# Mixer: small per-head statistics tiles moved into one shared tile, and the squares scratch taken from the common work pool

A Trainium2 kernel in Tile, reviewed for correctness before it was run.

## The reference

~~~python
import jax, jax.numpy as jnp
from jax import lax
import numpy as np
import math
D_MODEL = 1024
BATCH = 1
SEQ = 256
DEPTH = 2
CHUNK = 64
EPS = 1e-6
N_A = DEPTH // 2
N_B = DEPTH - N_A
A_CHUNK = 128
A_DFF = 2 * D_MODEL
A_GROUPS = 8
A_GROUP_DIM = A_DFF // A_GROUPS
B_HEADS = 16
B_HEAD_DIM = D_MODEL // B_HEADS
N_LEFT_CHUNKS = 8
BAND = (N_LEFT_CHUNKS + 1) * CHUNK
MAX_REL = 256
ATTN_SCALE = B_HEAD_DIM ** -0.5
NEG_INF = -1e30
FFN_HIDDEN = -(-8 * D_MODEL // (3 * 256)) * 256
def _rms_norm(x, g):
    xf = x.astype(jnp.float32)
    y = xf * lax.rsqrt(jnp.mean(xf * xf, axis=-1, keepdims=True) + EPS)
    return (y * g.astype(jnp.float32)).astype(x.dtype)
def _spatial_mask():
    pos = jnp.arange(A_CHUNK) // CHUNK
    return pos[:, None] >= pos[None, :]
def _gmlp_mixer(x, g_norm, w_in, g_sgu, w_s, b_s, w_out):
    b, s, _ = x.shape
    h = _rms_norm(x, g_norm)
    z = jax.nn.gelu(h @ w_in, approximate=False)
    u, v = jnp.split(z, 2, axis=-1)
    v = _rms_norm(v, g_sgu)
    v = v.reshape(b, s // A_CHUNK, A_CHUNK, A_GROUPS, A_GROUP_DIM)
    w = w_s * _spatial_mask().astype(w_s.dtype)[None]
    v = jnp.einsum('gij,bnjgc->bnigc', w, v) + b_s.T[None, None, :, :, None]
    v = v.reshape(b, s, A_DFF)
    return (u * v) @ w_out
def _swiglu_ffn(x, g_norm, w_gate_up, w_down):
    h = _rms_norm(x, g_norm)
    gate, up = jnp.split(h @ w_gate_up, 2, axis=-1)
    return (jax.nn.silu(gate) * up) @ w_down
def _shared_kv(x, g_norm, w_kv):
    b, s, _ = x.shape
    h = _rms_norm(x, g_norm)
    k, v = jnp.split(h @ w_kv, 2, axis=-1)
    k = k.reshape(b, s, B_HEADS, B_HEAD_DIM)
    v = v.reshape(b, s, B_HEADS, B_HEAD_DIM)
    pad = ((0, 0), (N_LEFT_CHUNKS * CHUNK, 0), (0, 0), (0, 0))
    return jnp.pad(k, pad), jnp.pad(v, pad)
def _rel_index():
    qi = jnp.arange(CHUNK)[:, None]
    kj = jnp.arange(BAND)[None, :] - N_LEFT_CHUNKS * CHUNK
    return jnp.clip(qi - kj, -MAX_REL, MAX_REL) + MAX_REL
def _chunked_relbias_attention(x, g_norm, w_q, rel_table, w_o, k_pad, v_pad):
    b, s, _ = x.shape
    n_chunks = s // CHUNK
    q = (_rms_norm(x, g_norm) @ w_q).reshape(b, n_chunks, CHUNK, B_HEADS, B_HEAD_DIM)
    q = jnp.moveaxis(q, 1, 0)
    bias = rel_table[:, _rel_index()].astype(jnp.float32)
    key_offset = jnp.arange(BAND) - N_LEFT_CHUNKS * CHUNK
    def attend(args):
        c, q_c = args
        k_c = lax.dynamic_slice_in_dim(k_pad, c * CHUNK, BAND, axis=1)
        v_c = lax.dynamic_slice_in_dim(v_pad, c * CHUNK, BAND, axis=1)
        sc = jnp.einsum('bqhd,bkhd->bhqk', q_c, k_c).astype(jnp.float32) * ATTN_SCALE + bias
        valid = (c * CHUNK + key_offset) >= 0
        sc = jnp.where(valid, sc, NEG_INF)
        p = jax.nn.softmax(sc, axis=-1).astype(v_c.dtype)
        return jnp.einsum('bhqk,bkhd->bqhd', p, v_c)
    o = lax.map(attend, (jnp.arange(n_chunks), q))
    o = jnp.moveaxis(o, 0, 1).reshape(b, s, D_MODEL)
    return o @ w_o
def _normal(key, shape, scale):
    return jax.random.normal(key, shape, jnp.float32) * scale
def first_inputs(seed: int = 0) -> dict:
    key = jax.random.key(seed)
    ks = jax.random.split(key, 18)
    return {
        "x": _normal(ks[0], (BATCH, SEQ, D_MODEL), 1.0),
        "a_norm": 1.0 + _normal(ks[1], (N_A, D_MODEL), 0.02),
        "a_w_in": _normal(ks[2], (N_A, D_MODEL, 2 * A_DFF), D_MODEL ** -0.5),
        "a_sgu_norm": 1.0 + _normal(ks[3], (N_A, A_DFF), 0.02),
        "a_w_spatial": _normal(ks[4], (N_A, A_GROUPS, A_CHUNK, A_CHUNK), A_CHUNK ** -0.5),
        "a_b_spatial": 1.0 + _normal(ks[5], (N_A, A_GROUPS, A_CHUNK), 0.1),
        "a_w_out": _normal(ks[6], (N_A, A_DFF, D_MODEL), A_DFF ** -0.5),
        "kv_norm": 1.0 + _normal(ks[7], (D_MODEL,), 0.02),
        "w_kv": _normal(ks[8], (D_MODEL, 2 * D_MODEL), D_MODEL ** -0.5),
        "b_norm": 1.0 + _normal(ks[9], (N_B, D_MODEL), 0.02),
        "b_w_q": _normal(ks[10], (N_B, D_MODEL, D_MODEL), D_MODEL ** -0.5),
        "b_rel_bias": _normal(ks[11], (N_B, B_HEADS, 2 * MAX_REL + 1), 0.1),
        "b_w_o": _normal(ks[12], (N_B, D_MODEL, D_MODEL), D_MODEL ** -0.5),
        "ffn_norm": 1.0 + _normal(ks[13], (DEPTH, D_MODEL), 0.02),
        "ffn_w_gate_up": _normal(ks[14], (DEPTH, D_MODEL, 2 * FFN_HIDDEN), D_MODEL ** -0.5),
        "ffn_w_down": _normal(ks[15], (DEPTH, FFN_HIDDEN, D_MODEL), FFN_HIDDEN ** -0.5),
        "final_norm": 1.0 + _normal(ks[16], (D_MODEL,), 0.02),
    }
def first_block(x, a_norm, a_w_in, a_sgu_norm, a_w_spatial, a_b_spatial, a_w_out,
              kv_norm, w_kv, b_norm, b_w_q, b_rel_bias, b_w_o,
              ffn_norm, ffn_w_gate_up, ffn_w_down, final_norm):
    k_pad = v_pad = None
    for layer in range(DEPTH):
        if layer < N_A:
            i = layer
            x = x + _gmlp_mixer(x, a_norm[i], a_w_in[i], a_sgu_norm[i],
                                a_w_spatial[i], a_b_spatial[i], a_w_out[i])
        else:
            if layer == N_A:
                k_pad, v_pad = _shared_kv(x, kv_norm, w_kv)
            i = layer - N_A
            x = x + _chunked_relbias_attention(x, b_norm[i], b_w_q[i], b_rel_bias[i],
                                               b_w_o[i], k_pad, v_pad)
        x = x + _swiglu_ffn(x, ffn_norm[layer], ffn_w_gate_up[layer], ffn_w_down[layer])
    return _rms_norm(x, final_norm)
CONV_CH = D_MODEL // 4
CONV_WIDTH = 31
MOBA_HEADS = 4
MOBA_HEAD_DIM = D_MODEL // 16
MOBA_WIDTH = MOBA_HEADS * MOBA_HEAD_DIM
MOBA_BLOCK = 256
MOBA_TOPK = 3
MOBA_Q_CHUNK = 64
GLA_HEADS = 4
GLA_WIDTH = D_MODEL // 2
GLA_DV = GLA_WIDTH // GLA_HEADS
GLA_DK = GLA_DV // 2
GLA_GATE_RANK = 16
GLA_TAU = 16.0
GLA_CHUNK = 32
MIX_WIDTH = CONV_CH + MOBA_WIDTH + GLA_WIDTH
D_FF = 2816
FFN_CONV_WIDTH = 3
NORM_EPS = 1e-6
NEG_INF_2 = -1e30
COL_A = 2 * CONV_CH
COL_B = 3 * MOBA_WIDTH
COL_C_Q = GLA_HEADS * GLA_DK
COL_C_K = GLA_HEADS * GLA_DK
COL_C_V = GLA_WIDTH
COL_C_G = GLA_GATE_RANK
COL_C_R = GLA_WIDTH
COL_C = COL_C_Q + COL_C_K + COL_C_V + COL_C_G + COL_C_R
IN_COLS = COL_A + COL_B + COL_C
def rms_norm(x, g, eps=NORM_EPS):
    xf = x.astype(jnp.float32)
    y = xf * lax.rsqrt(jnp.mean(xf * xf, axis=-1, keepdims=True) + eps)
    return (y * g.astype(jnp.float32)).astype(x.dtype)
def head_rms_norm(x, g, n_heads):
    B, S, W = x.shape
    xf = x.astype(jnp.float32).reshape(B, S, n_heads, W // n_heads)
    y = xf * lax.rsqrt(jnp.mean(xf * xf, axis=-1, keepdims=True) + NORM_EPS)
    return (y.reshape(B, S, W) * g.astype(jnp.float32)).astype(x.dtype)
def layer_norm(x, g, b, eps=1e-5):
    xf = x.astype(jnp.float32)
    mu = jnp.mean(xf, axis=-1, keepdims=True)
    var = jnp.mean(jnp.square(xf - mu), axis=-1, keepdims=True)
    y = (xf - mu) * lax.rsqrt(var + eps)
    return (y * g.astype(jnp.float32) + b.astype(jnp.float32)).astype(x.dtype)
def causal_depthwise_conv(x, w, b):
    W = w.shape[0]
    y = lax.conv_general_dilated(
        x, w[:, None, :].astype(x.dtype), window_strides=(1,), padding=[(W - 1, 0)],
        dimension_numbers=("NWC", "WIO", "NWC"), feature_group_count=x.shape[-1])
    return y + b.astype(x.dtype)
def conformer_conv(a_val, a_gate, conv_w, conv_b, ln_g, ln_b):
    h = a_val * jax.nn.sigmoid(a_gate)
    h = causal_depthwise_conv(h, conv_w, conv_b)
    h = layer_norm(h, ln_g, ln_b)
    return jax.nn.silu(h)
def moba_attention(q, k, v):
    B, S, H, dh = q.shape
    s_pad = ((S + MOBA_BLOCK - 1) // MOBA_BLOCK) * MOBA_BLOCK
    pad = [(0, 0), (0, s_pad - S), (0, 0), (0, 0)]
    qp = jnp.pad(q, pad).transpose(0, 2, 1, 3)
    kp = jnp.pad(k, pad).transpose(0, 2, 1, 3)
    vp = jnp.pad(v, pad).transpose(0, 2, 1, 3)
    nb = s_pad // MOBA_BLOCK
    topk = min(MOBA_TOPK, nb)
    kb = kp.reshape(B, H, nb, MOBA_BLOCK, dh)
    vb = vp.reshape(B, H, nb, MOBA_BLOCK, dh)
    k_mean = jnp.mean(kb.astype(jnp.float32), axis=3)
    nq = s_pad // MOBA_Q_CHUNK
    q_chunks = qp.reshape(B, H, nq, MOBA_Q_CHUNK, dh).transpose(2, 0, 1, 3, 4)
    scale = 1.0 / math.sqrt(dh)
    chunks_per_block = MOBA_BLOCK // MOBA_Q_CHUNK
    gather_blocks = jax.vmap(jax.vmap(lambda t, i: t[i]))
    def one_chunk(args):
        c, qc = args
        own = c // chunks_per_block
        q_pos = c * MOBA_Q_CHUNK + jnp.arange(MOBA_Q_CHUNK)
        gate = jnp.einsum("bhqd,bhnd->bhqn", qc.astype(jnp.float32), k_mean)
        gate = jnp.where(jnp.arange(nb) < own, gate, NEG_INF_2)
        _, idx = lax.top_k(gate, topk)
        valid = idx < own
        ks = gather_blocks(kb, idx)
        vs = gather_blocks(vb, idx)
        l_sel = jnp.einsum("bhqd,bhqtkd->bhqtk", qc, ks).astype(jnp.float32) * scale
        l_sel = jnp.where(valid[..., None], l_sel, NEG_INF_2).reshape(B, H, MOBA_Q_CHUNK, topk * MOBA_BLOCK)
        k_own = lax.dynamic_index_in_dim(kb, own, axis=2, keepdims=False)
        v_own = lax.dynamic_index_in_dim(vb, own, axis=2, keepdims=False)
        k_pos = own * MOBA_BLOCK + jnp.arange(MOBA_BLOCK)
        l_own = jnp.einsum("bhqd,bhkd->bhqk", qc, k_own).astype(jnp.float32) * scale
        l_own = jnp.where(k_pos[None, :] <= q_pos[:, None], l_own, NEG_INF_2)
        p = jax.nn.softmax(jnp.concatenate([l_sel, l_own], axis=-1), axis=-1)
        p_sel = p[..., : topk * MOBA_BLOCK].reshape(B, H, MOBA_Q_CHUNK, topk, MOBA_BLOCK).astype(vs.dtype)
        p_own = p[..., topk * MOBA_BLOCK:].astype(v_own.dtype)
        return (jnp.einsum("bhqtk,bhqtkd->bhqd", p_sel, vs)
                + jnp.einsum("bhqk,bhkd->bhqd", p_own, v_own))
    out = lax.map(one_chunk, (jnp.arange(nq), q_chunks))
    out = out.transpose(1, 0, 3, 2, 4).reshape(B, s_pad, H, dh)
    return out[:, :S].astype(q.dtype)
def gla_chunked(q, k, v, log_a):
    B, S, H, DK = q.shape
    DV = v.shape[-1]
    C = GLA_CHUNK
    nc = S // C
    def to_chunks(t):
        return t.astype(jnp.float32).reshape(B, nc, C, H, t.shape[-1]).transpose(0, 3, 1, 2, 4)
    qc, kc, vc, gc = to_chunks(q), to_chunks(k), to_chunks(v), to_chunks(log_a)
    G = jnp.cumsum(gc, axis=3)
    gamma = G[:, :, :, -1:, :]
    qg = qc * jnp.exp(G)
    kg = kc * jnp.exp(-G)
    kd = kc * jnp.exp(gamma - G)
    tril = jnp.tril(jnp.ones((C, C), dtype=bool))
    attn = jnp.where(tril, jnp.einsum("bhnid,bhnjd->bhnij", qg, kg), 0.0)
    o_intra = jnp.einsum("bhnij,bhnje->bhnie", attn, vc)
    d_state = jnp.einsum("bhnjd,bhnje->bhnde", kd, vc)
    decay = jnp.exp(gamma[:, :, :, 0, :])
    def step(state, inp):
        d, ds = inp
        return d[..., None] * state + ds, state
    _, s_prev = lax.scan(step, jnp.zeros((B, H, DK, DV), jnp.float32),
                         (jnp.moveaxis(decay, 2, 0), jnp.moveaxis(d_state, 2, 0)))
    s_prev = jnp.moveaxis(s_prev, 0, 2)
    o = o_intra + jnp.einsum("bhnid,bhnde->bhnie", qg, s_prev)
    return o.transpose(0, 2, 3, 1, 4).reshape(B, S, H, DV).astype(v.dtype)
def second_inputs(seed: int = 0) -> dict:
    key = jax.random.key(seed)
    ks = jax.random.split(key, 20)
    f32 = jnp.float32
    n = lambda k, shape, s: jax.random.normal(k, shape, f32) * s
    return {
        "x": n(ks[0], (BATCH, SEQ, D_MODEL), 1.0),
        "norm_mix_g": 1.0 + n(ks[1], (DEPTH, D_MODEL), 0.05),
        "w_in": n(ks[2], (DEPTH, D_MODEL, IN_COLS), D_MODEL ** -0.5),
        "conv_w": n(ks[3], (DEPTH, CONV_WIDTH, CONV_CH), CONV_WIDTH ** -0.5),
        "conv_b": n(ks[4], (DEPTH, CONV_CH), 0.02),
        "conv_ln_g": 1.0 + n(ks[5], (DEPTH, CONV_CH), 0.05),
        "conv_ln_b": n(ks[6], (DEPTH, CONV_CH), 0.02),
        "moba_out_g": 1.0 + n(ks[7], (DEPTH, MOBA_WIDTH), 0.05),
        "gla_gate_w": n(ks[8], (DEPTH, GLA_GATE_RANK, GLA_HEADS * GLA_DK), GLA_GATE_RANK ** -0.5),
        "gla_gate_b": n(ks[9], (DEPTH, GLA_HEADS * GLA_DK), 0.1),
        "gla_out_g": 1.0 + n(ks[10], (DEPTH, GLA_WIDTH), 0.05),
        "w_out": n(ks[11], (DEPTH, MIX_WIDTH, D_MODEL), MIX_WIDTH ** -0.5),
        "norm_ffn_g": 1.0 + n(ks[12], (DEPTH, D_MODEL), 0.05),
        "ffn_w_up": n(ks[13], (DEPTH, D_MODEL, 2 * D_FF), D_MODEL ** -0.5),
        "ffn_conv_w": n(ks[14], (DEPTH, FFN_CONV_WIDTH, 2 * D_FF), FFN_CONV_WIDTH ** -0.5),
        "ffn_conv_b": n(ks[15], (DEPTH, 2 * D_FF), 0.02),
        "ffn_w_down": n(ks[16], (DEPTH, D_FF, D_MODEL), D_FF ** -0.5),
        "final_g": 1.0 + n(ks[17], (D_MODEL,), 0.05),
    }
def second_block(x, norm_mix_g, w_in, conv_w, conv_b, conv_ln_g, conv_ln_b, moba_out_g,
              gla_gate_w, gla_gate_b, gla_out_g, w_out, norm_ffn_g, ffn_w_up, ffn_conv_w,
              ffn_conv_b, ffn_w_down, final_g):
    B, S, _ = x.shape
    o1 = COL_A
    o2 = o1 + COL_B
    o3 = o2 + COL_C_Q
    o4 = o3 + COL_C_K
    o5 = o4 + COL_C_V
    o6 = o5 + COL_C_G
    for l in range(DEPTH):
        h = rms_norm(x, norm_mix_g[l])
        p = h @ w_in[l].astype(h.dtype)
        y_a = conformer_conv(p[..., :CONV_CH], p[..., CONV_CH:o1],
                             conv_w[l], conv_b[l], conv_ln_g[l], conv_ln_b[l])
        qkv = p[..., o1:o2].reshape(B, S, 3, MOBA_HEADS, MOBA_HEAD_DIM)
        y_b = moba_attention(qkv[:, :, 0], qkv[:, :, 1], qkv[:, :, 2]).reshape(B, S, MOBA_WIDTH)
        y_b = head_rms_norm(y_b, moba_out_g[l], MOBA_HEADS)
        q_c = p[..., o2:o3].reshape(B, S, GLA_HEADS, GLA_DK) * (GLA_DK ** -0.5)
        k_c = p[..., o3:o4].reshape(B, S, GLA_HEADS, GLA_DK)
        v_c = p[..., o4:o5].reshape(B, S, GLA_HEADS, GLA_DV)
        gate_logit = (p[..., o5:o6] @ gla_gate_w[l].astype(p.dtype)).astype(jnp.float32) \
            + gla_gate_b[l].astype(jnp.float32)
        log_a = (jax.nn.log_sigmoid(gate_logit) / GLA_TAU).reshape(B, S, GLA_HEADS, GLA_DK)
        y_c = gla_chunked(q_c, k_c, v_c, log_a).reshape(B, S, GLA_WIDTH)
        y_c = head_rms_norm(y_c, gla_out_g[l], GLA_HEADS) * jax.nn.silu(p[..., o6:])
        y = jnp.concatenate([y_a, y_b, y_c], axis=-1) @ w_out[l].astype(x.dtype)
        x = x + y
        h = rms_norm(x, norm_ffn_g[l])
        u = causal_depthwise_conv(h @ ffn_w_up[l].astype(h.dtype), ffn_conv_w[l], ffn_conv_b[l])
        x = x + (jax.nn.silu(u[..., :D_FF]) * u[..., D_FF:]) @ ffn_w_down[l].astype(x.dtype)
    return rms_norm(x, final_g)
def setup_inputs(seed=0):
    out = dict(first_inputs(seed))
    for name, value in second_inputs(seed + 1).items():
        if name != "x":
            out[name + "_2"] = value
    return out
def reference(
    x, a_norm, a_w_in, a_sgu_norm, a_w_spatial, a_b_spatial, a_w_out, kv_norm, w_kv, b_norm,
    b_w_q, b_rel_bias, b_w_o, ffn_norm, ffn_w_gate_up, ffn_w_down, final_norm, norm_mix_g_2,
    w_in_2, conv_w_2, conv_b_2, conv_ln_g_2, conv_ln_b_2, moba_out_g_2, gla_gate_w_2,
    gla_gate_b_2, gla_out_g_2, w_out_2, norm_ffn_g_2, ffn_w_up_2, ffn_conv_w_2, ffn_conv_b_2,
    ffn_w_down_2, final_g_2,
):
    x = first_block(
        x, a_norm, a_w_in, a_sgu_norm, a_w_spatial, a_b_spatial, a_w_out, kv_norm, w_kv, b_norm,
        b_w_q, b_rel_bias, b_w_o, ffn_norm, ffn_w_gate_up, ffn_w_down, final_norm,
    )
    return second_block(
        x, norm_mix_g_2, w_in_2, conv_w_2, conv_b_2, conv_ln_g_2, conv_ln_b_2, moba_out_g_2,
        gla_gate_w_2, gla_gate_b_2, gla_out_g_2, w_out_2, norm_ffn_g_2, ffn_w_up_2,
        ffn_conv_w_2, ffn_conv_b_2, ffn_w_down_2, final_g_2,
    )
_drawn_inputs = setup_inputs
def setup_inputs(seed=0):
    import zlib
    import numpy as np
    out = dict(_drawn_inputs(seed))
    spreads = {}
    factors = {'a_sgu_norm': 4.077,
     'kv_norm': 6.094,
     'b_norm': 8.0,
     'b_rel_bias': 3.802,
     'conv_b_2': 2.864,
     'conv_ln_b_2': 6.536,
     'ffn_conv_b_2': 3.083}
    for name, (base, spread) in spreads.items():
        noise = np.random.default_rng([zlib.crc32(name.encode()), seed]).standard_normal(out[name].shape)
        drawn = base * np.exp(spread * noise) if base else spread * noise
        out[name] = __import__('jax').numpy.asarray(drawn.astype(out[name].dtype))
    for name, factor in factors.items():
        out[name] = (out[name] * factor).astype(out[name].dtype)
    return out
~~~

## The kernel before

This version passed the check below.

Parts that the change does not touch are left out, as marked.

~~~python
from contextlib import ExitStack
import concourse.bass as bass
import concourse.tile as tile
from concourse import mybir
from concourse._compat import with_exitstack
from concourse.masks import make_identity
F32 = mybir.dt.float32
F32R = mybir.dt.float32r
U32 = mybir.dt.uint32
AF = mybir.ActivationFunctionType
ALU = mybir.AluOpType
AX = mybir.AxisListType
P = 128
S = 256
D = 1024
KD = D // P
FH = 2816
NPAIR = FH // P
NEG = -1.0e30
LOOK = 8
NBIG = 12
RAW = 3
DEFER = 4
WARM = 10
MID = (21, 23, 23)
TAPS = (1, 5, 0, 5, 2, 4, 7, 3, 2, 4)
JOBS = (14, 14, 18, 23, 23, 25, 25, 28, 28, 31, 32, 36, 39, 39, 39, 40, 42, 42, 42, 44, 39, 40)
LAST = (0, 512, 768, 1024)
HALF = 576
C_FCV = 0
C_CV = C_FCV + 2 * 44 * 4
NPRM = C_CV + 2 * 2 * 34
K_TRI, K_AFT, K_CAUS, NCST = 0, 128, 256, 512
class Stream:
# ... lines 35 to 51 left out
    def dma(self, parts=1, between=None):
# ... lines 53 to 56 left out
        t = self.raw_pool.tile([P, 2048], F32, tag="raw", name="raw")
# ... lines 58 to 66 left out
    def _hi(self):
# ... lines 68 to 80 left out
        hi = p.tile([P, 1024], F32R, tag=a, name=a, bufs=n)
        lo = p.tile([P, 1024], F32R, tag=b, name=b, bufs=n)
# ... lines 83 to 123 left out
class Net:
    def __init__(self, ctx, tc, a, out, units):
# ... lines 126 to 128 left out
        self.cst = en(tc.tile_pool(name="cst", bufs=1))
        self.cst.tile([P, 32], F32, name="pad")
        self.raw_pool = en(tc.tile_pool(name="raw", bufs=RAW))
        self.wpool = en(tc.tile_pool(name="w", bufs=LOOK))
        self.hpool = en(tc.tile_pool(name="h", bufs=4))
        self.work = en(tc.tile_pool(name="work", bufs=2))
        self.small = en(tc.tile_pool(name="small", bufs=8))
        self.small.tile([P, 48], F32, tag="pad", name="pad", bufs=1)
        self.psum = en(tc.tile_pool(name="psum", bufs=8, space=bass.MemoryType.PSUM))
        en(tc.manual_schedule(engines={mybir.EngineType.SP}))
        self.ws = Stream(nc, self.raw_pool, self.wpool, units)
        self.x = [self.cst.tile([P, D], F32, name=f"x{t}") for t in range(2)]
        self.acc = None
        self.own = {}
    def gain(self, *srcs):
        g = self.work.tile([P, D], F32, tag="gain", name="gain", bufs=2)
# ... lines 145 to 152 left out
    def mm(self, shape, name="mm"):
        return self.psum.tile(shape, F32, tag="mm", name=name, bufs=8)
# ... lines 155 to 158 left out
    def squares(self, t, h, ss, src=None):
        sq = self.work.tile([P, 512], F32, tag="sq", name="sq", bufs=1)
        self.nc.scalar.activation(
            sq, (self.x[t] if src is None else src)[:, h * 512 : (h + 1) * 512], AF.Square, scale=1.0 / 32.0,
            accum_out=ss[:, h : h + 1],
        )
    def rstd_of(self, ss):
        ms = self.small.tile([P, 1], F32, tag="ms", name="ms")
        self.nc.gpsimd.tensor_scalar(ms, ss[:, 0:1], 1e-6, None, op0=ALU.add)
        self.nc.gpsimd.tensor_scalar(ms, ss[:, 1:2], ms, None, op0=ALU.add)
        r = self.small.tile([P, 1], F32, tag="rs", name="rs")
# ... lines 170 to 175 left out
    def new_ss(self):
        return self.small.tile([P, 2], F32, tag="ss", name="ss")
    def scaled(self, t, r, g, out=None):
        y = out if out is not None else self.work.tile([P, D], F32, tag="hn", name="hn", bufs=2)
# ... lines 180 to 185 left out
    def new_hT(self):
        return tuple(
            self.hpool.tile([P, KD, S], F32R, tag="hT", name=n) for n in ("hTh", "hTl")
# ... lines 189 to 243 left out
    def add_twice(self, t, ss, g, mid=None):
        nc = self.nc
        s2 = self.new_ss()
        xs = self.work.tile([P, D], F32, tag="hn", name="xs", bufs=2)
# ... lines 248 to 255 left out
        v = self.small.tile([P, 8], F32, tag="tw", name="tw", bufs=2)
# ... lines 257 to 306 left out
    def begin(self):
        nc, a = self.nc, self.a
        nc.scalar.preload_act_table_set("gelu_and_others")
        gc = self.cst.tile([P, 64], F32, name="gc")[:, :KD]
# ... lines 311 to 318 left out
        self.prm = self.cst.tile([P, 512], F32, name="prm")[:, :NPRM]
        self.k = self.cst.tile([P, NCST], F32, name="k")
        self.ident = self.cst.tile([P, P], F32, name="ident")
        make_identity(nc, self.ident)
        self.mhalf = self.cst.tile([P, 64], F32, name="mhalf")[:, :8]
# ... lines 324 to 330 left out
        ys = [self.work.tile([P, KD, P], F32, tag="hn", name="hn", bufs=2) for t in range(2)]
# ... lines 332 to 353 left out
    def gmlp(self, start, hT, half_in, warm, rest, rstd):
        nc = self.nc
        with self.tc.tile_pool(name="gm", bufs=1) as pool:
            v = [pool.tile([P, 2048], F32, name=f"v{t}") for t in range(2)]
            ssv = [pool.tile([P, 64], F32, name=f"ssv{t}")[:, :4] for t in range(2)]
            wsT = pool.tile([P, 8, P], F32, name="wsT")
            gs = self.a["a_sgu_norm"]
            def vcols(c, t, ps):
                cs = slice(c * 512, (c + 1) * 512)
                nc.scalar.activation(v[t][:, cs], ps, AF.Gelu, scale=rstd[t])
                sq = self.work.tile([P, 512], F32, tag="sq", name="sq", bufs=1)
                nc.scalar.activation(sq, v[t][:, cs], AF.Square, scale=1.0 / 32.0,
                                     accum_out=ssv[t][:, c : c + 1])
            pss = [self.mm([P, 512]) for t in range(2)]
# ... lines 368 to 408 left out
            for c in range(1, 4):
# ... lines 410 to 416 left out
                if c == 1:
# ... lines 418 to 420 left out
                    brow = pool.tile([P, D], F32, name="brow")
                    b = self.a["a_b_spatial"]
                    nc.sync.dma_start(brow, bass.AP(tensor=b.tensor, offset=b.offset, ap=[[0, P], [1, D]]))
                    ones = pool.tile([P, P], F32, name="ones")
# ... lines 425 to 432 left out
            for t in range(2):
                ms = self.small.tile([P, 1], F32, tag="ms", name="ms")
                nc.vector.tensor_reduce(ms, ssv[t], AX.X, ALU.add)
                ms2 = self.small.tile([P, 1], F32, tag="ms", name="ms")
                nc.vector.tensor_scalar(ms2, ms, 0.5, 1e-6, op0=ALU.mult, op1=ALU.add)
                r = self.small.tile([P, 1], F32, tag="rs", name="rs")
# ... lines 439 to 447 left out
            rrow = pool.tile([P, S], F32, name="rrow")
            rps = self.mm([P, S], "rrow")
            for t in range(2):
                dg = pool.tile([P, P], F32, tag="dg", name="dg", bufs=2)
# ... lines 452 to 456 left out
            def group(g):
# ... lines 458 to 460 left out
                u = pool.tile([P, 2, S], F32, tag="u", name="u", bufs=2)
# ... lines 462 to 470 left out
                vs = pool.tile([P, 4, P], F32, tag="vs", name="vs", bufs=2)
# ... lines 472 to 474 left out
                uv = tuple(
                    pool.tile([P, 2, S], F32R, tag=n, name=n, bufs=4) for n in ("uvh", "uvl")
# ... lines 477 to 503 left out
    def ffn(self, hT, fin, next_gains, conv=None, final=False):
        nc = self.nc
        with self.tc.tile_pool(name="ff", bufs=1) as pool:
            self.ws.ext(pool, DEFER)
            acts = {}
            def finish(i, ps):
                if conv is None:
                    g, u = ps[:, 0, :], ps[:, 1, :]
                else:
                    gu = pool.tile([P, 2, S], F32, tag="gu", name="gu", bufs=2)
# ... lines 514 to 527 left out
                sg = pool.tile([P, S], F32, tag="sg", name="sg", bufs=2)
                nc.scalar.activation(sg, g, AF.Silu)
                nc.vector.tensor_mul(sg, sg, u)
                act = tuple(
                    pool.tile([P, S], F32R, tag=n, name=n, bufs=7) for n in ("ah", "al")
# ... lines 533 to 537 left out
            for t in range(2):
                ps = self.mm([P, 512])
                self.mmA(ps, hT, t, ws, 512, 2, fin if t == 0 else None)
                gr = self.work.tile([P, 512], F32, tag="hn", name="gr", bufs=2)
# ... lines 542 to 594 left out
    def sm_scores(self, pool, qk, bias, normalise, zb):
# ... lines 596 to 604 left out
        for e in range(2):
            z = pool.tile([P, 384], F32, tag="z", name="z", bufs=zb)
            st = pool.tile([P, 4], F32, tag="st", name="st", bufs=8)
# ... lines 608 to 625 left out
    def sm_trans(self, pool, zs, zb, on=(0, 1)):
# ... lines 627 to 633 left out
        for e in range(2):
            pT = pool.tile([P, 3, P], F32, tag="pT", name="pT", bufs=zb)
# ... lines 636 to 641 left out
    def attention(self, hTs, fin, second, next_gains):
        nc = self.nc
        hkv, hq = hTs
        with self.tc.tile_pool(name="at", bufs=1) as pool:
            v = [pool.tile([P, D], F32, name=f"v{t}") for t in range(2)]
            rel = self.a["rel"]
            acts, qks, biases, zss, pTss = {}, {}, {}, {}, {}
            def load_bias(s):
                bt = pool.tile([P, 2, 256], F32, tag="bias", name="bias", bufs=4)
                nc.sync.dma_start(bt, rel[s])
                nc.gpsimd.memset(bt[0:64, :, 192:256], NEG)
                biases[s] = bt
            for c in range(2):
                ids, ws = self.ws.take(4)
                cs = slice(c * 512, (c + 1) * 512)
                for t in range(2):
                    ps = self.mm([P, 512])
                    self.mmA(ps, hkv, t, ws, 512, 2, fin if c == 0 and t == 0 else None)
                    nc.scalar.activation(v[t][:, cs], ps, AF.Copy)
                    self.ws.pump(2)
                    if t == 1:
                        second(c)
                self.ws.release(ids)
                self.ws.pump(2)
            for s in range(3):
                load_bias(s)
            def project(s, ws, ps, which):
                self.mmB(ps[:, which, :], (hq, hkv)[which], ws)
            def scores(s):
                bt = biases.pop(s)
                zss[s] = self.sm_scores(pool, qks.pop(s), [bt[:, 0, :], bt[:, 1, :]], True, 4)[0]
            def trans(s):
                pTss[s] = self.sm_trans(pool, zss.pop(s), 4)
            def pv(s):
                pTs = pTss.pop(s)
                po = self.mm([P, S], "po")
                for j in range(2):
                    for e in range(2):
                        c = slice((2 * s + e) * 64, (2 * s + e + 1) * 64)
                        r = slice(64 * e, 64 * e + 64)
                        nc.tensor.matmul(po[r, j * P :], lhsT=v[j][:, c],
                                         rhs=pTs[e][:, 2 * j : 2 + j, :], start=j == 0, stop=j == 1)
                act = tuple(
                    pool.tile([P, S], F32R, tag=n, name=n, bufs=8) for n in ("ah", "al")
                )
                self.split2(act[0], act[1], po)
                acts[s] = act
            gs = None
            for s in range(8):
                ids, ws = self.ws.take(2)
                ps = self.mm([P, 2, S])
                project(s, ws[0], ps, 1)
                if s >= 2:
                    trans(s - 2)
                if s >= 1:
                    scores(s - 1)
                self.ws.pump(1)
                if s + 3 < 8:
                    load_bias(s + 3)
                project(s, ws[1], ps, 0)
                self.ws.release(ids)
                qk = pool.tile([P, 2, S], F32, tag="qk", name="qk", bufs=2)
                nc.scalar.activation(qk[:, 0, :], ps[:, 0, :], AF.Copy, scale=0.125)
                nc.vector.tensor_copy(qk[:, 1, :], ps[:, 1, :])
                qks[s] = qk
                if s >= 2:
                    pv(s - 2)
                self.ws.pump(1)
            gs = [self.gain(g) for g in next_gains]
            self.new_acc()
            def wo(s, tiles):
                ids, ws = self.ws.take(1)
                for t in tiles:
                    self.down(t, [(acts[s], ws[0])], s == 0, s == 7)
                if len(tiles) == 2:
                    self.ws.release(ids)
                self.ws.pump(1)
                return ids, (acts[s], ws[0])
            trans(6)
            wo(0, (0, 1))
            scores(7)
            pv(6)
            wo(1, (0, 1))
            wo(2, (0, 1))
            trans(7)
            wo(3, (0, 1))
            pv(7)
            held = [wo(s, (0,)) for s in (4, 5)]
            ids, ws = self.ws.take(2)
            parts = [(acts[6 + i], ws[i]) for i in range(2)]
            self.down(0, parts, False, True)
            held += [([i], p) for i, p in zip(ids, parts)]
            def tail(mid=None):
                self.down(1, [p for _, p in held], False, True, mid)
                for ids, _ in held:
                    self.ws.release(ids)
            return self.boundary(gs, tail)
    def mixer(self, l, hT, fin, next_gains):
        nc = self.nc
        k, prm = self.k, self.prm
        tri = k[:, K_TRI : K_TRI + P]
        aft = k[:, K_AFT : K_AFT + P]
        caus = k[:, K_CAUS : K_CAUS + 256]
        with self.tc.tile_pool(name="mx", bufs=1) as pool:
            def buf(shape, name, bufs=1):
                return pool.tile(shape, F32, tag=name, name=name, bufs=bufs)
            def big(shape, name):
                return pool.tile(shape, F32, tag="big", name=name, bufs=NBIG)
            gw = buf([17, 256], "gw")
            nc.sync.dma_start(gw, self.a[f"gate{l}"])
            misc = buf([P, 64], "misc")
            og = misc[:, :8]
            nc.sync.dma_start(og, self.a[f"out_g{l}"])
            for i, f in enumerate(W_OUT_ORDER):
                if f > 1:
                    self.ws.row_gain[self.ws.order[False][23 + i]] = og[:, f : f + 1]
            gT = buf([17, S], "gT")
            nc.gpsimd.memset(gT, 1.0)
            hpad = buf([P, 2, 32 + S], "hpad")[:, :, 2:]
            nc.gpsimd.memset(hpad[:, :, 0:30], 0.0)
            state0 = buf([P, 2, P], "state")
            nc.gpsimd.memset(state0, 0.0)
            cw = C_CV + l * 68
            taps = [[], []]
            def bgrun(n):
                for _ in range(n):
                    for q in taps if len(taps[0]) == len(taps[1]) else [max(taps, key=len)]:
                        if q:
                            q.pop(0)()
            def step(pumps, n):
                for j in range(pumps):
                    self.ws.pump(1)
                    bgrun(n // pumps + (j < n % pumps))
            vc = [big([P, 512], f"vc{t}") for t in range(2)]
            ids2, ws2 = self.ws.take(4)
            def vcc(t, mid=None):
                ps = self.mm([P, 512])
                self.mmA(ps, hT, t, ws2, 512, 2, mid)
                nc.scalar.activation(vc[t], ps, AF.Copy)
            vcc(0, fin)
            for t, r in self.own.items():
                nc.vector.tensor_scalar(self.x[t], self.x[t], r, None, op0=ALU.mult)
            self.own = {}
            y = buf([P, 2, S], "cy")
            def tap(s, j):
                w = cw + s * 34 + j
                nc.vector.scalar_tensor_tensor(y[:, s, :], hpad[:, s, j : j + S],
                                               prm[:, w : w + 1], y[:, s, :],
                                               op0=ALU.mult, op1=ALU.add)
            def conv_in(s):
                ps = self.mmB2(hT)
                th = buf([P, S], "th", 2)
                nc.scalar.activation(th, ps[:, 1, :], AF.Tanh, scale=0.5)
                nc.vector.scalar_tensor_tensor(hpad[:, s, 30:], th, 1.0, ps[:, 0, :],
                                               op0=ALU.add, op1=ALU.mult)
                w = cw + s * 34
                nc.scalar.activation(y[:, s, :], hpad[:, s, 30:], AF.Identity,
                                     scale=prm[:, w + 30 : w + 31], bias=prm[:, w + 31 : w + 32])
                taps[s] += [lambda j=j: tap(s, j) for j in range(30)]
            conv_in(0)
            step(2, TAPS[0])
            conv_in(1)
            step(2, TAPS[1])
            vb = [buf([P, 256], f"vb{t}") for t in range(2)]
            g16 = [misc[:, 16 + 16 * t : 32 + 16 * t] for t in range(2)]
            ids1, ws1 = self.ws.take(3)
            gt_ps = self.mm([16, S], "gt")
            for t in range(2):
                ps = self.mm([P, 272])
                self.mmA(ps, hT, t, ws1, 272, 3, step=320)
                nc.scalar.activation(g16[t], ps[:, 256:272], AF.Copy)
                nc.scalar.activation(vb[t], ps[:, 0:256], AF.Copy)
                step(1, TAPS[2])
            self.ws.release(ids1)
            vcc(1)
            self.ws.release(ids2)
            for t in range(2):
                nc.tensor.transpose(gt_ps[:, t * P : (t + 1) * P], g16[t], self.ident)
            nc.scalar.activation(gT[0:16, :], gt_ps, AF.Copy)
            step(3, TAPS[3])
            qks = []
            def qk_out(ps):
                qk = big([P, 2, S], "qk")
                nc.scalar.activation(qk[:, 0, :], ps[:, 0, :], AF.Copy, scale=0.125)
                nc.scalar.activation(qk[:, 1, :], ps[:, 1, :], AF.Copy)
                qks.append(qk)
            ids, ws = self.ws.take(2)
            ps = self.mm([P, 2, S])
            self.mmB(ps[:, 0, :], hT, ws[0])
            lg = self.mm([P, 2, S], "lg")
            for t in range(2):
                nc.tensor.matmul(lg[:, t, :], lhsT=gT[:, t * P : (t + 1) * P], rhs=gw,
                                 start=True, stop=True)
            la = big([P, 2, S], "la")
            last = nc.scalar.activation(la, lg, AF.Abs)
            with self.tc.issue_after(last.ins):
                ld = nc.scalar.preload_act_table_set("natural_log_exp_and_others")
            with self.tc.issue_after(ld.ins):
                nc.scalar.activation(la, la, AF.Exp, scale=-1.0)
            nc.scalar.activation(la, la, AF.Ln, bias=1.0)
            nc.vector.scalar_tensor_tensor(la, lg, 0.0, la, op0=ALU.min, op1=ALU.subtract)
            self.mmB(ps[:, 1, :], hT, ws[1])
            self.ws.release(ids)
            qk_out(ps)
            step(2, TAPS[4])
            qk_out(self.mmB2(hT))
            sm0, sums0 = self.sm_scores(pool, qks[0], [caus, caus], False, 4)
            step(2, TAPS[5])
            ids, ws = self.ws.take(2)
            qps = self.mm([P, 2, S])
            self.mmB(qps[:, 0, :], hT, ws[0])
            gts = []
            for m in (tri, aft):
                gt = self.mm([P, 2, S], "gt")
                for s in range(2):
                    for t in range(2):
                        nc.tensor.matmul(gt[:, s, t * P : (t + 1) * P],
                                         lhsT=la[:, t, s * P : (s + 1) * P], rhs=m,
                                         start=True, stop=True)
                gts.append(gt)
            eG = big([P, 2, S], "eG")
            enG = big([P, 2, S], "enG")
            kdx = big([P, 2, S], "kdx")
            nc.scalar.activation(eG, gts[0], AF.Exp)
            nc.scalar.activation(enG, gts[0], AF.Exp, scale=-1.0)
            nc.scalar.activation(kdx, gts[1], AF.Exp)
            self.mmB(qps[:, 1, :], hT, ws[1])
            self.ws.release(ids)
            qg = big([P, 2, S], "qg")
            kg = big([P, 2, S], "kg")
            kd = big([P, 2, S], "kd")
            nc.vector.scalar_tensor_tensor(qg, qps, 0.125, eG, op0=ALU.mult, op1=ALU.mult)
            sm1, sums1 = self.sm_scores(pool, qks[1], [caus, caus], False, 4)
            step(2, TAPS[6])
            am = []
            for e in range(2):
                m = big([P, 4, P], f"am{e}")
                nc.gpsimd.memset(m, 0.0)
                am.append(m)
            ps = self.mmB2(hT)
            nc.vector.tensor_mul(kd, ps, kdx)
            nc.vector.tensor_mul(kg, ps, enG)
            pT0 = self.sm_trans(pool, sm0, 4, (0, 0))
            step(2, TAPS[7])
            kdT = big([P, 2, 2, P], "kdT")
            dS = [None] * 4
            aps = []
            tri_b = tri.bitcast(U32)[:, None, :].to_broadcast([P, 4, P])
            st = [state0]
            def kd_trans():
                ps = self.mm([P, 2, 2, P], "tr")
                for t in range(2):
                    for s in range(2):
                        nc.tensor.transpose(ps[:, t, s, :], kd[:, s, t * P : (t + 1) * P], self.ident)
                nc.scalar.activation(kdT, ps, AF.Copy)
            def incr(c):
                t, rg = divmod(c, 4)
                if t == 0:
                    dS[rg] = self.mm([P, 2, 2, P], f"dS{rg}")
                rr = slice(rg * 32, rg * 32 + 32)
                for h in range(4):
                    s, e = divmod(h, 2)
                    nc.tensor.matmul(
                        dS[rg][64 * e : 64 * e + 64, t, s, :],
                        lhsT=kdT[rr, t, s, 64 * e : 64 * e + 64],
                        rhs=vc[t][rr, h * P : (h + 1) * P], start=True, stop=True,
                        tile_position=(rg * 32, 64 * e))
                n = buf([P, 2, P], f"state{c}")
                if c == 0:
                    nc.scalar.activation(n, dS[rg][:, t], AF.Copy)
                else:
                    for s in range(2):
                        nc.vector.scalar_tensor_tensor(
                            n[:, s, :], st[c][:, s, :],
                            eG[:, s, c * 32 + 31 : c * 32 + 32], dS[rg][:, t, s, :],
                            op0=ALU.mult, op1=ALU.add)
                st.append(n)
            def scores_t(t):
                if t == 0:
                    aps[:] = [self.mm([P, 4, P], "at") for e in range(2)]
                ts = slice(t * P, (t + 1) * P)
                for s in range(2):
                    for e in range(2):
                        r = slice(64 * e, 64 * e + 64)
                        nc.tensor.matmul(aps[e][:, t * 2 + s, :], lhsT=kg[r, s, ts],
                                         rhs=qg[r, s, ts], start=True, stop=True)
                if t == 1:
                    for e in range(2):
                        nc.vector.copy_predicated(am[e], tri_b, aps[e])
            ids, ws = self.ws.take(4)
            yc = []
            def gate(t, extra):
                ps = self.mm([P, 512])
                self.mmA(ps, hT, t, ws, 512, 2, None, extra)
                th = big([P, 512], "thr")
                with self.tc.issue_after(ld2.ins):
                    nc.scalar.activation(th, ps, AF.Tanh, scale=0.5)
                nc.vector.scalar_tensor_tensor(th, th, 1.0, ps, op0=ALU.add, op1=ALU.mult)
                yc.append(th)
            with self.tc.issue_after(self.last_exp.ins):
                ld2 = nc.scalar.preload_act_table_set("silu_and_others")
            pT1 = self.sm_trans(pool, sm1, 4, (0, 0))
            jobs = [kd_trans] + [lambda t=t: scores_t(t) for t in range(2)]
            jobs += [lambda c=c: incr(c) for c in range(7)]
            jobs += [lambda e=e, t=t, s=s: out_c(e, t, s)
                     for e in range(2) for t in range(2) for s in range(2)]
            gate(0, [(f, at) for f, at in zip(jobs, JOBS)])
            step(2, TAPS[8])
            po = self.mm([P, 2, 4, 64], "pb")
            rb = buf([P, 2, 4], "rb")
            for s, (pTs, sums) in enumerate(((pT0, sums0), (pT1, sums1))):
                for e in range(2):
                    h = 2 * s + e
                    c = slice(h * 64, h * 64 + 64)
                    nc.vector.reciprocal(rb[:, :, h], sums[e][:, 2:4])
                    nc.tensor.matmul(po[:, 0, h, :], lhsT=pTs[e][:, 0, :], rhs=vb[0][:, c],
                                     start=True, stop=True)
                    nc.tensor.matmul(po[:, 1, h, :], lhsT=pTs[e][:, 1, :], rhs=vb[0][:, c],
                                     start=True, stop=False)
                    nc.tensor.matmul(po[:, 1, h, :], lhsT=pTs[e][:, 2, :], rhs=vb[1][:, c],
                                     start=False, stop=True)
            po8 = po.rearrange("p t h d -> p (t h) d")
            rb8 = rb.rearrange("p t h -> p (t h)")
            yb = big([P, 8, 64], "yb")
            nc.scalar.activation(yb, po8, AF.Square, scale=0.125)
            rb2 = buf([P, 8], "rb2")
            rb3 = buf([P, 8], "rb3")
            nc.vector.tensor_reduce(rb2, yb, AX.X, ALU.add)
            nc.vector.tensor_mul(rb3, rb8, rb8)
            nc.vector.tensor_mul(rb2, rb2, rb3)
            nc.vector.tensor_scalar(rb2, rb2, 1e-6, None, op0=ALU.add)
            self.pow(rb2, rb2, 8)
            nc.vector.tensor_mul(rb2, rb2, rb8)
            nc.vector.tensor_mul(yb, po8, rb2[:, :, None].to_broadcast([P, 8, 64]))
            bgrun(100)
            cps = self.mm([P, 2, S], "tr")
            for t in range(2):
                for s in range(2):
                    nc.tensor.transpose(cps[:, t, s * P : (s + 1) * P],
                                        y[:, s, t * P : (t + 1) * P], self.ident)
            yn = big([P, 2, S], "yn")
            for t in range(2):
                bs = self.small.tile([P, 6], F32, tag="bs", name="bs", bufs=2)
                mv = self.small.tile([P, 2], F32, tag="mv", name="mv", bufs=2)
                nc.vector.bn_stats(bs, cps[:, t, :])
                nc.vector.bn_aggr(mv, bs)
                rv = self.small.tile([P, 1], F32, tag="rv", name="rv", bufs=2)
                nc.vector.tensor_scalar(rv, mv[:, 1:2], 1e-5, None, op0=ALU.add)
                self.pow(rv, rv)
                nc.vector.tensor_scalar(yn[:, t, :], cps[:, t, :], mv[:, 0:1], rv,
                                        op0=ALU.subtract, op1=ALU.mult)
            oc = [None, None]
            def out_c(e, t, s):
                if t == 0 and s == 0:
                    oc[e] = self.mm([P, 4, P], "po")
                po = oc[e]
                r = slice(64 * e, 64 * e + 64)
                h = 2 * s + e
                nc.tensor.matmul(po[:, t * 2 + s, :], lhsT=am[e][:, t * 2 + s, :],
                                 rhs=vc[t][:, h * P : (h + 1) * P], start=True, stop=False)
                for q in range(4):
                    c = t * 4 + q
                    nc.tensor.matmul(
                        po[32 * q : 32 * q + 32, t * 2 + s, :],
                        lhsT=qg[r, s, c * 32 : c * 32 + 32], rhs=st[c][r, s, :],
                        start=False, stop=True, tile_position=(64 * e, 32 * q))
            ssc = buf([P, 8], "ssc")
            rsc = buf([P, 8], "rsc")
            sq = buf([P, P], "sqc")
            def out_norm(e):
                q = slice(e * 4, e * 4 + 4)
                for j in range(4):
                    nc.scalar.activation(sq, oc[e][:, j, :], AF.Square,
                                         scale=2.0 * float(P) ** -0.5,
                                         accum_out=ssc[:, e * 4 + j : e * 4 + j + 1])
                nc.vector.tensor_scalar(rsc[:, q], ssc[:, q], 4e-6, None, op0=ALU.add)
                self.pow(rsc[:, q], rsc[:, q], 4)
            yT = self.new_hT()
            def b_trans():
                ps = self.mm([P, 2, S], "tr")
                ybf = yb.rearrange("p (t h) d -> p t (h d)", t=2)
                for s in range(2):
                    for t in range(2):
                        nc.tensor.transpose(ps[:, s, t * P : (t + 1) * P],
                                            ybf[:, t, s * P : (s + 1) * P], self.ident)
                self.split2(yT[0][:, 2:4, :], yT[1][:, 2:4, :], ps)
            def conv_out():
                ps = self.mm([P, 2, S], "tr")
                for s in range(2):
                    for t in range(2):
                        nc.tensor.transpose(ps[:, s, t * P : (t + 1) * P],
                                            yn[:, t, s * P : (s + 1) * P], self.ident)
                za = big([P, 2, S], "za")
                for s in range(2):
                    w = cw + s * 34 + 32
                    nc.scalar.activation(za[:, s, :], ps[:, s, :], AF.Identity,
                                         scale=prm[:, w : w + 1], bias=prm[:, w + 1 : w + 2])
                tz = big([P, 2, S], "tz")
                nc.scalar.activation(tz, za, AF.Tanh, scale=0.5)
                nc.vector.scalar_tensor_tensor(za, tz, 1.0, za, op0=ALU.add, op1=ALU.mult)
                nc.scalar.activation(yT[0][:, 0:2, :], za, AF.Copy, scale=0.5)
                nc.vector.scalar_tensor_tensor(
                    yT[1][:, 0:2, :], za, 0.5, yT[0][:, 0:2, :].bitcast(F32),
                    op0=ALU.mult, op1=ALU.subtract)
            jobs[10:] = jobs[10:14] + [lambda: out_norm(0)] + jobs[14:] + [lambda: out_norm(1), b_trans, conv_out]
            gate(1, [(f, at - 24) for f, at in zip(jobs, JOBS)])
            self.ws.release(ids)
            step(2, TAPS[9])
            def c_out(t):
                for h in range(4):
                    s, e = divmod(h, 2)
                    cs = slice(h * P, (h + 1) * P)
                    nc.vector.scalar_tensor_tensor(
                        yc[t][:, cs], oc[e][:, t * 2 + s, :],
                        rsc[:, e * 4 + t * 2 + s : e * 4 + t * 2 + s + 1], yc[t][:, cs],
                        op0=ALU.mult, op1=ALU.mult)
            c_out(0)
            c_out(1)
            self.new_acc()
            def take(n, i0):
                ids_, ws_ = self.ws.take(n)
                o = W_OUT_ORDER[i0 : i0 + n]
                return ids_, [((yT[0][:, i, :], yT[1][:, i, :]), w) for i, w in zip(o, ws_)]
            for i in range(4):
                ids, pa = take(1, i)
                self.down(0, pa, i == 0, False)
                self.down(1, pa, i == 0, False)
                self.ws.release(ids)
                if i == 1:
                    for t in range(2):
                        ts = slice(t * P, (t + 1) * P)
                        ps = self.mm([P, 4, P], "tr")
                        for h in range(4):
                            nc.tensor.transpose(ps[:, h, :], yc[t][:, h * P : (h + 1) * P], self.ident)
                        self.split2(yT[0][:, 4:8, ts], yT[1][:, 4:8, ts], ps)
                self.ws.pump(1)
            gs = [self.gain(g) for g in next_gains]
            ids, pa = take(4, 4)
            self.down(0, pa, False, True)
            self.ws.pump(3)
            def tail(mid):
                self.down(1, pa, False, True, mid)
                self.ws.release(ids)
            return self.boundary(gs, tail)
    def run(self):
        a = self.a
        start = self.tc.manual_schedule()
        start.__enter__()
        hTs, fin, _ = self.gmlp(start, *self.begin())
        hTs, fin, second = self.ffn(hTs[0], fin, [a["kv_norm"], a["b_norm"]])
        hTs, fin, _ = self.attention(hTs, fin, second, [a["ffn_norm1"]])
        hTs, fin, _ = self.ffn(hTs[0], fin, [a["final_norm"], a["mix_norm0"]], final=True)
        for l in range(2):
            hTs, fin, _ = self.mixer(l, hTs[0], fin, [a[f"norm_ffn{l}"]])
            if l == 0:
                hTs, fin, _ = self.ffn(hTs[0], fin, [a["mix_norm1"]], conv=0)
            else:
                gs, tail = self.ffn(hTs[0], fin, [a["final_g"]], conv=1)
        self.finish(gs[0], tail)
    def finish(self, g, tail):
        nc = self.nc
        for t, cuts in enumerate(((0, 512, 1024), LAST)):
            if t == 1:
                for h in range(2):
                    x = self.x[1][:, h * 512 : h * 512 + 512]
                    nc.vector.tensor_add(x, self.acc[1][h], x)
                self.acc[1] = [self.mm([P, c1 - c0], "acc1") for c0, c1 in zip(cuts, cuts[1:])]
                tail(None, cuts)
            n = len(cuts) - 1
            ss = self.small.tile([P, n], F32, tag=f"fs{t}", name="fs", bufs=1)
            xg = self.work.tile([P, D], F32, tag="hn", name="xg", bufs=2)
            ms = self.small.tile([P, 1], F32, tag="ms", name="ms")
            for i, (c0, c1) in enumerate(zip(cuts, cuts[1:])):
# ... lines 1115 to 1117 left out
                sq = self.work.tile([P, 512], F32, tag="sq", name="sq", bufs=1)
                nc.scalar.activation(sq[:, : c1 - c0], x, AF.Square, scale=1.0 / 32.0,
                                     accum_out=ss[:, i : i + 1])
                nc.vector.tensor_mul(xg[:, c], x, g[:, c])
                nc.gpsimd.tensor_scalar(ms, ss[:, i : i + 1], 1e-6 if i == 0 else ms, None, op0=ALU.add)
            r = self.small.tile([P, 1], F32, tag="rs", name="rs")
            self.pow(r, ms)
            y = self.work.tile([P, D], F32, tag="gain", name="y", bufs=2)
# ... lines 1126 to 1130 left out
W_OUT_ORDER = (2, 3, 0, 1, 4, 5, 6, 7)
# ... lines 1132 to 1239 left out
def kernel(**inputs):
# ... lines 1241 to 1247 left out
    for name, v in packed.items():
        arrays[f"in_{name}"] = v
        a[name] = nc.dram_tensor(
            f"in_{name}", v.shape, _mybir.dt.from_np(v.dtype), kind="ExternalInput"
        ).ap()
    out = nc.dram_tensor("out", (1, S, D), F32, kind="ExternalOutput").ap()
# ... lines 1254 to 1259 left out
~~~

## The change

The change trims the SBUF footprint of the mixer's pool. Five [P, 8] statistics buffers (`rb`, `rb2`, `rb3`, `ssc`, `rsc`) become column ranges of `misc`, which already holds `og` and the two `g16` blocks and is widened from 64 to 128 columns. The discarded elementwise output of the squares in `out_norm` stops having its own 512-byte buffer and uses the `sq` scratch slot of the work pool, as the norm code elsewhere does. The arithmetic stays the same.

~~~diff
--- before.py
+++ after.py
@@ -748,9 +748,9 @@
             def big(shape, name):
                 return pool.tile(shape, F32, tag="big", name=name, bufs=NBIG)
             gw = buf([17, 256], "gw")
             nc.sync.dma_start(gw, self.a[f"gate{l}"])
-            misc = buf([P, 64], "misc")
+            misc = buf([P, 128], "misc")
             og = misc[:, :8]
             nc.sync.dma_start(og, self.a[f"out_g{l}"])
             for i, f in enumerate(W_OUT_ORDER):
                 if f > 1:
@@ -947,9 +947,9 @@
                      for e in range(2) for t in range(2) for s in range(2)]
             gate(0, [(f, at) for f, at in zip(jobs, JOBS)])
             step(2, TAPS[8])
             po = self.mm([P, 2, 4, 64], "pb")
-            rb = buf([P, 2, 4], "rb")
+            rb = misc[:, 48:56].rearrange("p (t h) -> p t h", t=2)
             for s, (pTs, sums) in enumerate(((pT0, sums0), (pT1, sums1))):
                 for e in range(2):
                     h = 2 * s + e
                     c = slice(h * 64, h * 64 + 64)
@@ -963,10 +963,10 @@
             po8 = po.rearrange("p t h d -> p (t h) d")
             rb8 = rb.rearrange("p t h -> p (t h)")
             yb = big([P, 8, 64], "yb")
             nc.scalar.activation(yb, po8, AF.Square, scale=0.125)
-            rb2 = buf([P, 8], "rb2")
-            rb3 = buf([P, 8], "rb3")
+            rb2 = misc[:, 56:64]
+            rb3 = misc[:, 64:72]
             nc.vector.tensor_reduce(rb2, yb, AX.X, ALU.add)
             nc.vector.tensor_mul(rb3, rb8, rb8)
             nc.vector.tensor_mul(rb2, rb2, rb3)
             nc.vector.tensor_scalar(rb2, rb2, 1e-6, None, op0=ALU.add)
@@ -1004,11 +1004,11 @@
                     nc.tensor.matmul(
                         po[32 * q : 32 * q + 32, t * 2 + s, :],
                         lhsT=qg[r, s, c * 32 : c * 32 + 32], rhs=st[c][r, s, :],
                         start=False, stop=True, tile_position=(64 * e, 32 * q))
-            ssc = buf([P, 8], "ssc")
-            rsc = buf([P, 8], "rsc")
-            sq = buf([P, P], "sqc")
+            ssc = misc[:, 72:80]
+            rsc = misc[:, 80:88]
+            sq = self.work.tile([P, 512], F32, tag="sq", name="sq", bufs=1)[:, :P]
             def out_norm(e):
                 q = slice(e * 4, e * 4 + 4)
                 for j in range(4):
                     nc.scalar.activation(sq, oc[e][:, j, :], AF.Square,
~~~

## The check

The check is the build for the chip, then a run in the instruction-level simulator with its race detector on. The run must end, and the outputs must be finite and agree with the reference within bounds. The ways it can end:

A. it passes
B. a data race: two accesses to the same memory (SBUF, PSUM or DRAM) that nothing orders, a PSUM bank conflict among them
C. a semaphore race: a wait that different increments can meet, or an increment or clear that is not ordered with a wait and can change what the wait sees
D. deadlock or hang: instructions wait on each other for ever, whether the build finds the cycle, the simulator stops, or the run times out
E. NaN or inf turns up in an output or on the way
F. wrong values: finite, but they differ from the reference by more than the check allows
G. a read of memory that was never written or still holds another tile's data, or an access out of bounds
H. the build refuses the kernel: no space, an operand or instruction that the hardware rules do not allow, or a check of the builder such as low-precision accumulation
I. the chip stops the program with an error

## The review, before the run

**Columns of `misc`.** `og` holds 0:8, and `g16` holds 16:32 and 32:48. The new ranges are `rb` 48:56, `rb2` 56:64, `rb3` 64:72, `ssc` 72:80 and `rsc` 80:88. They are disjoint and all lie under 128. The tile was widened in the same change, so 64:88 is in bounds. Safe.

**Order on `misc`.** The tile now has several writers: the SP DMA (`og`), ScalarE (`g16`, `ssc` through `accum_out`), VectorE (`rb`, `rb2`, `rb3`, `rsc`) and `self.pow`, whose body is not shown. PE reads `g16`, and the weight stream reads `og[:, f : f + 1]` through `row_gain`. Every pair that shares bytes is the same producer and consumer pair as before, and Tile orders it.
- If tracking is by region, no edge is added.
- If tracking is by whole tile, the extra edges run from earlier to later code. A late `og` reader might wait for `rb` or `rsc` writes, whose producers all come earlier in the program. This can cost time, but forward edges alone cannot form a cycle. SP, held in program order by `manual_schedule`, agrees with that direction.

**Uninitialised reads.**
- `rb[:, :, h]` writes columns 48+h and 52+h for h = 0..3, so all eight are written before `tensor_mul(rb3, rb8, rb8)`.
- `rb2` is written whole by `tensor_reduce`, and `rb3` whole by `tensor_mul`.
- `out_norm(e)` fills `ssc[:, e*4 .. e*4+3]` before reading `ssc[:, q]`, and `rsc[:, q]` is written before `pow` and `c_out`.
- The gaps 8:16 and 88:128 are never read.

**Views.** `misc[:, 48:56].rearrange("p (t h) -> p t h", t=2)` gives steps 4 and 1 with counts 2 and 4. `rb8` merges them back to step 1, count 8, because 4 = 1·4. Slicing a slice is already done with `og[:, f : f + 1]`. A `None` index followed by `to_broadcast` on a sliced view is already done for `tri_b`. `pow` already takes `rsc[:, q]`. All views start at partition 0, so the Vector engine page's hazard of two SBUF inputs starting in different quadrants does not arise.

**The shared `sq` slot, which deserves the least trust.** The tag has `bufs=1`, and one tile now lives across two jobs, `out_norm(0)` and `out_norm(1)`. A second `sq` tile first written between them would need a slot that cannot be freed until `out_norm(1)`.
- Only indices 0 to 4 of `JOBS` (14, 14, 18, 23, 23) are below 24, so they run in `gate(0)`. The rest run in `gate(1)` at `at - 24`.
- `out_norm(0)` is index 14 (39 → 15) and `out_norm(1)` is index 19 (44 → 20).
- Between them run `b_trans`, `conv_out` and four `out_c` jobs. None takes an `sq` tile.
- The earlier `sq` users belong to the previous boundary. The next ones come in `self.boundary(gs, tail)`, after `c_out`.
- The `tile()` call stands well before the first write, but no other `sq` tile is created in between, and the slot is given at the first write anyway.

The tile is [P, 512] like the others of its tag, and `[:, :P]` matches the [P, 128] input `oc[e][:, j, :]`. Nothing reads it: only `accum_out` matters. Its slot neighbours shown are ScalarE scratch writes too, and Tile's release covers any other engine.

**Space.** `misc` grows by 256 bytes per partition. Removing `sqc` alone frees 512, and the five small tiles free more. The work pool does not grow, since `sq` already exists at that size.

**Lifetime.** `misc` belongs to `mx`, as the removed tiles did. `c_out`, the last reader of `rsc`, runs inside the `with`. Layer 1 opens a new pool and a new `misc`.

**PSUM and numerics.** No bank, matmul flag or tile position changes. The scale `2.0 * float(P) ** -0.5`, the epsilon `4e-6` and the order of operations are untouched, so the values should be identical.

The remaining doubt is the omitted code: `mmA`, `boundary`, `pow` and the stream's use of `row_gain`. A hidden `sq` user in the omitted code that runs between the two jobs would be needed to break the slot argument, and nothing shown suggests one.

Chances: A 0.94, B 0.01, C 0.005, D 0.02, E 0.003, F 0.007, G 0.005, H 0.009, I 0.001.

Forecast: A

## The result

The version passed the check. It also gave the right result on a Trainium2 chip.

## An earlier try

An earlier version of this change was refused by the build:

~~~text
ValueError: Not enough space for pool "mx" with 55.5 kb per partition, max_allocated=0 in MemoryType.SB. There was 55.46875 kb per partition left
  Pool allocated at kernel.py:745
  line 1256, in kernel: tile_kernel(tc, a, out, units)
~~~

From that version to this one:

~~~diff
--- before.py
+++ after.py
@@ -1001,19 +1001,19 @@
                                  rhs=vc[t][:, h * P : (h + 1) * P], start=True, stop=False)
                 for q in range(4):
                     c = t * 4 + q
                     nc.tensor.matmul(
                         po[32 * q : 32 * q + 32, t * 2 + s, :],
                         lhsT=qg[r, s, c * 32 : c * 32 + 32], rhs=st[c][r, s, :],
                         start=False, stop=True, tile_position=(64 * e, 32 * q))
             ssc = misc[:, 72:80]
             rsc = misc[:, 80:88]
-            sq = buf([P, P], "sqc")
+            sq = self.work.tile([P, 512], F32, tag="sq", name="sq", bufs=1)[:, :P]
             def out_norm(e):
                 q = slice(e * 4, e * 4 + 4)
                 for j in range(4):
                     nc.scalar.activation(sq, oc[e][:, j, :], AF.Square,
                                          scale=2.0 * float(P) ** -0.5,
                                          accum_out=ssc[:, e * 4 + j : e * 4 + j + 1])
                 nc.vector.tensor_scalar(rsc[:, q], ssc[:, q], 4e-6, None, op0=ALU.add)
                 self.pow(rsc[:, q], rsc[:, q], 4)
             yT = self.new_hT()
~~~

## Which parts matter

Each of these was run through the same check:

- the change without its part at lines 752 to 752 (from `misc = buf([P, 64], "misc")`) of the kernel before: was refused by the build ("IndexError: slice (Some(64), Some(72), None) for dimension 1 is out of range [0, 64] for [128, 64] /   line 1256, in kernel: tile_kernel(tc, a, out, units) /   line 1134, in tile_kernel: Net(ctx, tc, a, out, units).run()")
- the change without its part at lines 951 to 951 (from `rb = buf([P, 2, 4], "rb")`) of the kernel before: passed the check
- the change without its part at lines 1008 to 1010 (from `ssc = buf([P, 8], "ssc")`) of the kernel before: was refused by the build ("ValueError: Not enough space for pool "mx" with 55.5625 kb per partition, max_allocated=0 in MemoryType.SB. There was 55.46875 kb per partition left /   Pool allocated at kernel.py:745 /   line 1256, in kernel: tile_kernel(tc, a, out, units)")

## Why

**Space in "mx" decides, and the runs price it.** The earlier try had the widened `misc = buf([P, 128], "misc")` and the moved statistics, but kept `sq = buf([P, P], "sqc")`. The build refused it: "Not enough space for pool "mx" with 55.5 kb per partition", with "55.46875 kb per partition left". That is 32 bytes too much.

The run that leaves out lines 1008 to 1010 brings back `ssc`, `rsc` and `sqc` together. It needed 55.5625 kb, which is 64 bytes more than the earlier try. Two [P, 8] float32 tiles of 32 bytes account for those 64 bytes, so a small tile costs its 32 bytes here.

The other totals follow by arithmetic:
- **Kernel before:** 55.5 kb less 256 bytes of `misc` plus 5 × 32 = 160 bytes, or 55.40625 kb. It fitted with 64 bytes to spare.
- **Earlier try:** widening costs 256 bytes and the five small tiles give back 160, a net 96 bytes against 64 spare.
- **Passing version:** dropping the 512 bytes of `sqc` gives 55.0 kb.
- **Without the `rb` part:** 55.03125 kb, and that run passed. Moving `rb` is therefore not needed for the fit.

**The borrowed slot costs "work" nothing.** The "sq" tag already has tiles of [P, 512] with `bufs=1`, and tiles of one tag share slots sized to the largest.

**Bounds of `misc`.** `rb3 = misc[:, 64:72]`, `ssc = misc[:, 72:80]` and `rsc = misc[:, 80:88]` need the wider tile. With 64 columns the build stops at "slice (Some(64), Some(72), None) for dimension 1 is out of range [0, 64]".

**Disjoint columns keep the values right.** `og` has 0:8, `g16` has 16:48, and the statistics have 48:88 in blocks of eight. Had `rb2` been laid over `rb`, `nc.vector.tensor_reduce(rb2, yb, AX.X, ALU.add)` would have destroyed the reciprocals before `nc.vector.tensor_mul(rb3, rb8, rb8)` read them. The result would be finite but wrong (not run).

**The "sq" slot.** One tile is written by both `out_norm(0)` and `out_norm(1)`. They are indices 14 and 19 of the job list, at 39 − 24 = 15 and 44 − 24 = 20 of `gate(1)`. The `out_c`, `b_trans` and `conv_out` bodies between them request no "sq" tile.

Suppose another ScalarE function between the two had first written a second "sq" tile. In code order `out_norm(0)` takes the only slot, the second tile asks next, and `out_norm(1)` is the holder's last access. The second tile would wait for a release that needs `out_norm(1)`. Tile may issue `out_norm(1)` first if its inputs are ready. If `out_norm(1)` depended on the second tile's write, or if the engine were held in program order, neither could go first, and that deadlock would be found at the build. This case is not run.

Nothing reads `sq`; only `accum_out` into `ssc` matters, and Tile orders the VectorE read `nc.vector.tensor_scalar(rsc[:, q], ssc[:, q], 4e-6, None, op0=ALU.add)` after it.

**What is not settled.** No run isolates the slot argument or the packing order inside `misc`. No run shows whether sharing `misc` adds waits or costs time, and no timing is given. The bodies of `mmA`, `pump` and `split2` are not tested separately; the pass only shows that they do not upset the slot.

## On a chip

The version also gave the right result on a Trainium2 chip, so the simulator pass is confirmed for that run; other input draws and timing stay open. The Trainium skill's page "VectorE: DVE Perf Modes" reports that a [P, 1] statistic used as the next Vector instruction's scalar operand without a semaphore comes back stale on silicon, and that the drain does not make a read after a write on the same engine safe, so the `rb2` and `rsc` chains rest on the waits that Tile emits.

## The review in hindsight

The forecast of A was right. Two steps carried it.

The first was the space comparison: "`misc` grows by 256 bytes per partition. Removing `sqc` alone frees 512". The earlier try confirms that `sqc` is the part that pays: with it kept, the same kernel was 32 bytes over.

The second was the slot trace, which placed `out_norm(0)` at 15 and `out_norm(1)` at 20 and found no other "sq" tile in between. The check agrees, although no run tests that step alone.

One thing was left uncounted. "the five small tiles free more" gives no figure: they free 160 bytes, less than the 256 that `misc` gains, so the columns moved alone make the pool larger. That sum could be done from the shapes and would have shown that the `sq` line is needed for the change to shrink the pool at all. It does not affect the forecast, because the net of all parts is 416 bytes less.

## What to carry to other kernels

When small tiles are packed into a wider one, add up the bytes on both sides: here 160 bytes were removed and 256 added, and a pool with 64 bytes spare no longer fitted until a 512-byte scratch tile went too. Check that every new column range lies within the widened tile, since the build refuses a slice past its edge. When a scratch tile moves to a shared tag with one buffer, list every tile of that tag that is first written between its first and last use.
